# A change to a kernel

A Trainium2 kernel in raw Bass. Each change is traced through the code before it is run; then its result is given, and at the end why.

## The inputs

From the reference program:

~~~python
D_MODEL = 1024
BATCH = 1
SEQ = 256
DEPTH = 1
HEAD_DIM = 64
HEADS_PER_GROUP = 4
ATTN_GROUPS = ((128, 1), (512, 4), (2048, 16))
N_ATTN_HEADS = HEADS_PER_GROUP * len(ATTN_GROUPS)
ATTN_WIDTH = N_ATTN_HEADS * HEAD_DIM
KEYS_PER_QUERY = ATTN_GROUPS[0][0] // ATTN_GROUPS[0][1] + 1
MAX_WINDOW = max(w for w, _ in ATTN_GROUPS)
Q_BLOCK = 128
NEG_INF = -1e30
CONV_CH = 512
CONV_WIDTH = 31
N_BRANCHES = 2
IN_COLS = 2 * CONV_CH + 3 * ATTN_WIDTH + N_BRANCHES * D_MODEL
REL_BUCKETS = 32
REL_MAX_DISTANCE = 2048
PEER_HEADS = 8
PEER_N_KEYS = 128
PEER_N_EXPERTS = PEER_N_KEYS * PEER_N_KEYS
PEER_KEY_DIM = 256
PEER_TOPK = 16
TOKEN_CHUNK = 128
EPS = 1e-6
kernel_name = "hybrid_conv_dilattn_peer_block"
_drawn_inputs = setup_inputs
def setup_inputs(seed: int = 0) -> dict:
    key = jax.random.key(seed)
    ks = jax.random.split(key, 20)
    f32 = jnp.float32
    nrm = lambda k, shape, s: jax.random.normal(k, shape, f32) * s
    L, D = DEPTH, D_MODEL
    return {
        "x": nrm(ks[0], (BATCH, SEQ, D), 1.0),
        "w_in": nrm(ks[1], (L, D, IN_COLS), D ** -0.5),
        "conv_b_glu": nrm(ks[2], (L, 2 * CONV_CH), 0.02),
        "conv_dw_w": nrm(ks[3], (L, CONV_WIDTH, 1, CONV_CH), CONV_WIDTH ** -0.5),
        "conv_dw_b": nrm(ks[4], (L, CONV_CH), 0.02),
        "conv_ln_g": 1.0 + nrm(ks[5], (L, CONV_CH), 0.02),
        "conv_ln_b": nrm(ks[6], (L, CONV_CH), 0.02),
        "conv_w_proj": nrm(ks[7], (L, CONV_CH, D), CONV_CH ** -0.5),
        "conv_b_proj": nrm(ks[8], (L, D), 0.02),
        "q_norm_g": 1.0 + nrm(ks[9], (L, HEAD_DIM), 0.02),
        "k_norm_g": 1.0 + nrm(ks[10], (L, HEAD_DIM), 0.02),
        "rel_bias": nrm(ks[11], (REL_BUCKETS, N_ATTN_HEADS), 0.5),
        "attn_w_proj": nrm(ks[12], (L, ATTN_WIDTH, D), ATTN_WIDTH ** -0.5),
        "mix_w_out": nrm(ks[13], (L, D, D), D ** -0.5),
        "norm1_g": 1.0 + nrm(ks[14], (L, D), 0.02),
        "norm2_g": 1.0 + nrm(ks[15], (L, D), 0.02),
        "peer_w_q": nrm(ks[16], (L, D, PEER_HEADS * PEER_KEY_DIM), D ** -0.5),
        "peer_sub_keys": nrm(ks[17], (L, PEER_HEADS, 2, PEER_N_KEYS, PEER_KEY_DIM // 2), (PEER_KEY_DIM // 2) ** -0.5),
        "peer_u": nrm(ks[18], (L, PEER_N_EXPERTS, D), D ** -0.5),
        "peer_v": nrm(ks[19], (L, PEER_N_EXPERTS, D), 0.5),
    }
def setup_inputs(seed=0):
    import zlib
    import numpy as np
    out = dict(_drawn_inputs(seed))
    spreads = {}
    factors = {'q_norm_g': 5.217, 'k_norm_g': 6.511}
    for name, (base, spread) in spreads.items():
        noise = np.random.default_rng([zlib.crc32(name.encode()), seed]).standard_normal(out[name].shape)
        drawn = base * np.exp(spread * noise) if base else spread * noise
        out[name] = __import__('jax').numpy.asarray(drawn.astype(out[name].dtype))
    for name, factor in factors.items():
        out[name] = (out[name] * factor).astype(out[name].dtype)
    return out
~~~

## The kernel

This version passes the check below. Parts that the changes do not touch are left out, as marked.

~~~python
from contextlib import ExitStack
import numpy as np
import concourse.bass as bass
from concourse import mybir
F32 = mybir.dt.float32
F32R = mybir.dt.float32r
U32 = mybir.dt.uint32
F16 = mybir.dt.float16
ALU = mybir.AluOpType
ACT = mybir.ActivationFunctionType
AX = mybir.AxisListType
P = 128
D = 1024
T = 256
KB = D // P
TC = T // P
CONV_CH, TAPS = 512, 31
CB = CONV_CH // P
HEADS, HD = 12, 64
SLOTS, GROUPS = 4, 3
AW = HEADS * HD
AB = AW // P
WINDOWS = ((128, 1), (512, 4), (2048, 16))
BUCKETS, MAX_DISTANCE = 32, 2048
PH, NK, TOPK = 8, 128, 16
HALVES = 2 * PH
EPS = 1e-6
NEG = -1e30
LOWEST = -3.0e38
BW = 384
T_GLU, T_QK, T_V, T_GATE = 0, 8, 20, 26
T_CONV, T_ATT, T_MIX, T_WQ = 42, 46, 52, 60
N_FRONT = 76
N_U = N_V = NK
RING = 4
LEAD = 3
CHUNK_STEPS = PH // 2 + 9
TOP_TILES = 48
EXP_TILE = 52
PICK_TILE = 60
HALF = NK // 2
GATE_SCALE = 2.0 ** 15
WARM_UP = 12
G_SHARED = N_FRONT + HALF + LEAD
TOK = 8
QUAD = 4
GROUPS_N = T // TOK
BIAS_AT = {1: (7, 8, 9), 2: (10, 11)}
QSS_AT, KSS_AT, KB_AT = 15, 20, 22
SCORES_AT = {24: (0, 1), 25: (2, 3), 26: (4, 5), 27: (6,), 28: (7,), 29: (8,), 30: (9,), 31: (10,), 32: (11,)}
LNSUM_AT, LNVAR_AT = 37, 40
WEIGHTS_AT = 35
TAPS_AT = {}
# ... lines 54 to 89 left out
        last = AB * b + AB - 1
# ... lines 91 to 95 left out
ORDER = jobs_in_order()
STEP_OF_JOB = {job: i + 1 for i, (job, _) in enumerate(ORDER) if job}
STEP_OF_TILE = {tile: i + 1 for i, (_, tile) in enumerate(ORDER) if tile is not None}
FRONT_STEPS = len(ORDER)
N_SC = 2 * HALVES // 4
JOBS = [job for job, _ in ORDER if job] + [("sc", j) for j in range(N_SC)]
_first_pT, _mix = JOBS.index(("pT", 0)), JOBS.index(("mix", 0))
BANK_OF = {job: i % 6 if i < _first_pT else (i - _first_pT) % 8 if i < _mix else 4 + (i - _mix + 2) % 4
           for i, job in enumerate(JOBS)}
BY_DVE = ("kb", "score", "lnsum", "o", "conv", "attn", "mix")
def freed_by_dve(job):
    return job[0] in BY_DVE or (job[0] in ("glu", "pT") and job[1] % 2 == 1)
FREED = {}
# ... lines 109 to 112 left out
QUADS = [(0, 2), (1, 3), (4, 6), (5, 7), (8, 10), (9, 11)]
C_N1, C_N2, C_GLU, C_DW, C_DWB = 0, 8, 16, 24, 24 + CB * TAPS
C_LNG = C_DWB + CB
C_LNB = C_LNG + CB
C_BP = C_LNB + CB
C_QG = C_BP + KB
C_KG = C_QG + 1
N_COLS = C_KG + 1
def hybrid_block(nc, x_t, front, cols, rel_bias, onehot, sub_keys, u_tiles, v_tiles, out):
    toeplitz = nc.dram_tensor("toeplitz", (HEADS, P * BW), F32, kind="Internal").ap()
    with ExitStack() as ctx:
        def sb(name, shape, dt=F32, stack=ctx):
            return stack.enter_context(nc.sbuf_tensor(name, shape, dt))
        def sem(name):
            return ctx.enter_context(nc.semaphore(name))
        bank = [ctx.enter_context(nc.psum_tensor(f"bank{i}", [P, 512], F32)) for i in range(8)]
        raw = sb("raw", [P, RING, D])
        hi = sb("hi", [P, RING, D], F32R)
        lo = sb("lo", [P, RING, D], F32R)
        nrm_hi = sb("nrm_hi", [P, KB, T], F32R)
        nrm_lo = sb("nrm_lo", [P, KB, T], F32R)
        ident = sb("ident", [P, P])
        iota = sb("iota", [P, TOPK])
        inner = ExitStack()
        def tmp(name, shape, dt=F32):
            return sb(name, shape, dt, inner)
# ... lines 139 to 165 left out
        iota_nk = sb("iota_nk", [P, NK, QUAD], F16)
        keys = sb("keys", [P, 2, T], F16)
        parts = sb("parts", [P, T // QUAD, 2, QUAD], F16)
        ohA = sb("ohA", [P, 2, TOK // QUAD, NK, QUAD], F16)
        eqB = sb("eqB", [P, 2, TOK // QUAD, HALF, QUAD], F16)
        ohB = sb("ohB", [P, 2, TOK // QUAD, 2, HALF, QUAD], F16)
        p3 = prob[:, :].rearrange("p (h n) -> p h n", n=BW)
        qT = prob[:, 0:HALVES * T].rearrange("p (u t) -> p u t", t=T)
# ... lines 174 to 178 left out
        def part(t0, n):
            return act[:, t0:t0 + n, :].rearrange("p a t -> p (a t)")
        S = part(112, 16).rearrange("p (u n) -> p u n", n=NK)
# ... lines 182 to 195 left out
        pickf = part(81, 4).rearrange("p (a t) -> p a t", a=4)
# ... lines 197 to 204 left out
        pe_step = sem("pe_step")
        act_evac, dve_evac = sem("act_evac"), sem("dve_evac")
        const = sem("const")
# ... lines 208 to 220 left out
        merged, m_hi, m_lo = sem("merged"), sem("m_hi"), sem("m_lo")
        chain = sem("chain")
        sc_ready = sem("sc_ready")
        gelu_done = sem("gelu_done")
        top_done, gexp, gate_ready, pick_T, pick_ready = [sem(s) for s in (
            "top_done", "gexp", "gate_ready", "pick_T", "pick_ready")]
        second, spread, gate_mm, gated = sem("second"), sem("spread"), sem("gate_mm"), sem("gated")
        a_hi, a_lo = sem("a_hi"), sem("a_lo")
        y_began, y_first = sem("y_began"), sem("y_first")
        y_dve, y_act = sem("y_dve"), sem("y_act")
        def wait(eng, s, value):
            if not isinstance(value, int) or value > 0:
                eng.wait_ge(s, value)
        def freed(eng, job):
            wait(eng, dve_evac if freed_by_dve(job) else act_evac, FREED[job])
        def job_done(eng, job):
            eng.wait_ge(pe_step, STEP_OF_JOB[job])
        def step_of(base, it, j):
            if isinstance(it, int) and base + 4 * it + j < N_FRONT:
                return STEP_OF_TILE[base + 4 * it + j]
            return it * 4 + (FRONT_STEPS + base + j - N_FRONT + 1)
        def slot_of(base, j):
            return (base + j) % RING
        def uses(base, it, j):
            return it + ((base + j) // RING + 1)
        def wait_raw(eng, base, it, j):
            eng.wait_ge(raw_in[slot_of(base, j)], uses(base, it, j) * 16)
        def split_hi(act_e, base, it, j):
            s = slot_of(base, j)
            wait_raw(act_e, base, it, j)
            if not (isinstance(it, int) and base + 4 * it + j < RING):
                wait(act_e, pe_step, step_of(base - 4, it, j))
            act_e.copy(hi[:, s, :], raw[:, s, :]).then_inc(hi_ready, 1)
        def by_dve(base, j):
            if U0 + LEAD <= base + j < G_SHARED:
                return False
            return slot_of(base, j) == 3 or (base + j >= G_SHARED and slot_of(base, j) == 1)
        def wait_lo(eng, base, it, j):
            eng.wait_ge(lo_ready[slot_of(base, j)], uses(base, it, j))
        def split_lo(eng, base, it, j):
            s = slot_of(base, j)
            eng.wait_ge(hi_ready, it * 4 + (base + j + 1))
            eng.tensor_tensor(lo[:, s, :], raw[:, s, :], hi[:, s, :].bitcast(F32), ALU.subtract)\
               .then_inc(lo_ready[s], 1)
        def copy_pT(eng, copy, h):
            job_done(eng, ("pT", h))
            if h >= 4:
                job_done(eng, ("o", (h - 4) // 2))
            copy(pT[:, h % 4, :, :], bank[BANK_OF[("pT", h)]][:, 0:3 * P].rearrange("p (a n) -> p a n", a=3))\
                .then_inc(dve_evac if freed_by_dve(("pT", h)) else act_evac, 1)
        U0, V0 = N_FRONT, N_FRONT + N_U
        S_U, S_V = FRONT_STEPS, FRONT_STEPS + N_U
        block = ctx.enter_context(nc.Block())
        @block.sync
# ... lines 275 to 280 left out
            def load(src, base, it, j):
                if not (isinstance(it, int) and base + 4 * it + j < RING):
                    wait_lo(sp, base - 4, it, j)
                sp.dma_start(raw[:, slot_of(base, j), :], src).then_inc(raw_in[slot_of(base, j)], 16)
# ... lines 285 to 311 left out
        def _(pool):
            pool.memset(relx[BUCKETS:BUCKETS + 1, :], NEG).then_inc(const, 1)
            pool.wait_ge(const, 1)
            pool.memset(ones[:, :], 1.0).then_inc(const, 1)
# ... lines 316 to 326 left out
            def lo_of(g):
                if not by_dve(g, 0):
                    split_lo(pool, g, 0, 0)
# ... lines 330 to 341 left out
        def _(a):
            def split_norm(k, round_):
                a.wait_ge(normed, KB * round_ + k + 1)
                a.copy(nrm_hi[:, k, :], sq[:, k, :]).then_inc(nhi, 1)
            def bias_rows(h):
                job_done(a, ("bias", h))
                a.copy(p3[:, h, :], bank[BANK_OF[("bias", h)]][:, 0:BW]).then_inc(act_evac, 1)
# ... lines 349 to 365 left out
            def exp_of(s):
                c, pair = divmod(s, len(QUADS))
                w = P * (c + 1)
                a.wait_ge(score_max, s + 1)
                for h in QUADS[pair]:
                    pr = p3[:, h, c * P:c * P + w]
                    col = c * HEADS + h
                    a.activation(pr, pr, ACT.Exp, bias=negm[:, col:col + 1],
                                 accum_out=lsum[:, col:col + 1]).then_inc(exps, 1)
# ... lines 375 to 431 left out
            def gate_sigmoid(i):
                freed(a, ("gate", 2 * KB - 1))
                a.activation(gsig[:, 4 * i:4 * i + 4, :], gsig[:, 4 * i:4 * i + 4, :], ACT.Sigmoid)\
                 .then_inc(gates_ready, 1)
            def copy_o(b):
                job_done(a, ("o", b))
                a.copy(o_hi[:, b, :], bank[BANK_OF[("o", b)]][:, 0:T]).then_inc(o_hi_ready, 1)
            for b in range(AB):
                copy_pT(a, a.copy, 2 * b)
# ... lines 441 to 448 left out
                if b == 2:
                    a.wait_ge(silu, CB)
                    a.copy(cu_hi[:, :, :], acc[:, :, :]).then_inc(cu_h, 1)
            copy_o(AB - 1)
            for n in range(T_CONV, T_ATT):
                gate_sigmoid(n - T_CONV)
                split_hi(a, n + LEAD, 0, 0)
            for b in range(KB):
# ... lines 457 to 459 left out
                if b == 0:
                    job_done(a, ("gate", 2 * KB - 1))
                a.copy(nrm_hi[:, b, :], gsig[:, b, :]).then_inc(m_hi, 1)
            for b in range(KB):
                split_hi(a, T_MIX + b + LEAD, 0, 0)
# ... lines 465 to 471 left out
            for u in range(HALVES):
                split_hi(a, T_WQ + u + LEAD, 0, 0)
                job_done(a, ("wq", u))
                a.copy(qT[:, u, :], bank[BANK_OF[("wq", u)]][:, 0:T]).then_inc(act_evac, 1)
            for j in range(N_SC):
                a.wait_ge(sc_ready, j + 1)
                a.copy(S[:, 4 * j:4 * j + 4, :], bank[BANK_OF[("sc", j)]][:, :].rearrange(
                    "p (u n) -> p u n", n=NK)).then_inc(act_evac, 1)
            def gelu(base_i, it, j):
                a.wait_ge(pe_step, it * 4 + (S_U + base_i + j + 1))
                a.activation(act[:, it * 4 + (base_i + j), :], bank[4 + j % 2][:, 0:T], ACT.Gelu).then_inc(gelu_done, 1)
            a.preload_act_table(ACT.Gelu)
            with a.Fori(0, EXP_TILE // RING) as it:
                for j in range(RING):
                    split_hi(a, U0 + LEAD, it, j)
                    gelu(0, it, j)
            a.wait_ge(top_done, 1)
            a.activation(ex[:, :], ex[:, :], ACT.Exp).then_inc(gexp, 1)
            a.preload_act_table(ACT.Gelu)
            with a.Fori(EXP_TILE // RING, HALF // RING) as it:
                for j in range(RING):
                    split_hi(a, U0 + LEAD, it, j)
                    gelu(0, it, j)
            a.wait_ge(pick_ready, 2)
            with a.Fori(0, HALF // RING) as it:
                for j in range(RING):
                    split_hi(a, U0 + HALF + LEAD, it, j)
                    gelu(HALF, it, j)
            def a_split(base_i, it, j):
                wait(a, pe_step, it * 4 + (S_V + base_i + j - 3))
                a.copy(nrm_hi[:, (base_i + j) % RING, :], act[:, it * 4 + (base_i + j), :]).then_inc(a_hi, 1)
            a.wait_ge(pe_step, S_V)
            for half in range(2):
                a.wait_ge(gated, GROUPS_N * (half + 1))
                a_split(HALF * half, 0, 0)
                with a.Fori(0, HALF // RING - 1) as it:
# ... lines 508 to 515 left out
            a.wait_ge(y_first, 1)
            a.copy(yout[:, 512:D], bank[1][:, :]).then_inc(y_act, 1)
            a.wait_ge(pe_step, S_V + N_V)
            a.copy(yout[:, D + 512:2 * D], bank[3][:, :]).then_inc(y_act, 1)
        @block.vector
        def _(dve):
            links = [0]
            def link(ins):
                links[0] += 1
                ins.then_inc(chain, 1)
                dve.wait_ge(chain, links[0])
            def lo_of(g):
                if by_dve(g, 0):
                    split_lo(dve, g, 0, 0)
            def normalise(gain, round_):
                def lower(k):
                    dve.wait_ge(nhi, KB * round_ + k + 1)
                    dve.tensor_tensor(nrm_lo[:, k, :], sq[:, k, :], nrm_hi[:, k, :].bitcast(F32), ALU.subtract)\
                       .then_inc(nlo, 1)
                link(dve.reciprocal(rs[:, 0, 0:T], rs[:, 0, 0:T]))
                for k in range(KB):
                    dve.scalar_tensor_tensor(out=sq[:, k, :], in0=resid[:, k, :], scalar=prm[:, gain + k:gain + k + 1],
                                             in1=rs[:, 0, 0:T], op0=ALU.mult, op1=ALU.mult).then_inc(normed, 1)
                    if k:
                        lower(k - 1)
                lower(KB - 1)
# ... lines 542 to 556 left out
            def glu(b):
                job_done(dve, ("glu", 2 * b + 1))
                freed(dve, ("glu", 2 * b))
                dve.scalar_tensor_tensor(out=u_pad[:, b, TAPS - 1:], in0=bank[BANK_OF[("glu", 2 * b + 1)]][:, 0:T],
                                         scalar=prm[:, C_GLU + b:C_GLU + b + 1], in1=sig[:, b, :],
                                         op0=ALU.add, op1=ALU.mult).then_inc(dve_evac, 1)
# ... lines 563 to 576 left out
            def k_norm(i):
                two = qk[:, AB + 2 * i:AB + 2 * i + 2, :].rearrange("p a t -> p (a t)")
                job_done(dve, ("kb", i))
                if i == 0:
                    dve.wait_ge(gains_ready, 1)
                dve.scalar_tensor_tensor(out=two, in0=two, scalar=gains[:, 0:1], in1=bank[BANK_OF[("kb", i)]][:, :],
                                         op0=ALU.mult, op1=ALU.mult).then_inc(dve_evac, 1)
# ... lines 584 to 599 left out
            def group_weights():
                dve.wait_ge(lns, 1)
                link(dve.tensor_tensor(lse[:, :], lnl[:, :], negm[:, :], ALU.subtract))
                lse4 = lse[:, :].rearrange("p (c g s) -> p c s g", c=TC, g=GROUPS)
                for c in range(TC):
                    link(dve.tensor_reduce(gmax[:, c * SLOTS:(c + 1) * SLOTS], lse4[:, c], AX.X, ALU.max))
                for c in range(TC):
                    l3 = lse[:, c * HEADS:(c + 1) * HEADS].rearrange("p (g s) -> p g s", g=GROUPS)
                    m3 = gmax[:, c * SLOTS:(c + 1) * SLOTS].unsqueeze(1).broadcast_to([P, GROUPS, SLOTS])
                    dve.tensor_tensor(l3, l3, m3, ALU.subtract).then_inc(wexp, 1)
            def group_factors():
                dve.wait_ge(lns, 2)
                ew4 = ew[:, :].rearrange("p (c g s) -> p c s g", c=TC, g=GROUPS)
                for c in range(TC):
                    link(dve.tensor_reduce(gsum[:, c * SLOTS:(c + 1) * SLOTS], ew4[:, c], AX.X, ALU.add))
                for c in range(TC):
                    z3 = zz[:, c * HEADS:(c + 1) * HEADS].rearrange("p (g s) -> p g s", g=GROUPS)
                    l3 = lsum[:, c * HEADS:(c + 1) * HEADS].rearrange("p (g s) -> p g s", g=GROUPS)
                    g3 = gsum[:, c * SLOTS:(c + 1) * SLOTS].unsqueeze(1).broadcast_to([P, GROUPS, SLOTS])
                    link(dve.tensor_tensor(z3, l3, g3, ALU.mult))
                link(dve.reciprocal(fac[:, :], zz[:, :]))
                link(dve.tensor_tensor(fac[:, :], fac[:, :], ew[:, :], ALU.mult))
            def scale_probs(h):
                for c in range(TC):
                    pr = p3[:, h, c * P:(c + 1) * P + c * P]
                    col = c * HEADS + h
                    dve.tensor_scalar(pr, pr, fac[:, col:col + 1], None, ALU.mult).then_inc(scaled, 1)
# ... lines 627 to 665 left out
            def low_o(b):
                dve.wait_ge(o_hi_ready, b + 1)
                dve.tensor_tensor(o_lo[:, b, :], bank[BANK_OF[("o", b)]][:, 0:T], o_hi[:, b, :].bitcast(F32),
                                  ALU.subtract).then_inc(dve_evac, 1)
# ... lines 670 to 734 left out
            def candidates(c):
                t3 = topv[:, c * HALVES:(c + 1) * HALVES, :]
                link(dve.tensor_tensor(cand[:, :, :].rearrange("p h (a b) -> p h a b", a=TOPK),
                                       t3[:, 0::2, :].unsqueeze(3).broadcast_to([P, PH, TOPK, TOPK]),
                                       t3[:, 1::2, :].unsqueeze(2).broadcast_to([P, PH, TOPK, TOPK]), ALU.add))
            def lookup(c, w, stage):
# ... lines 741 to 750 left out
                else:
                    link(dve.tensor_reduce(sel[:, w, c, :], e3, AX.X, ALU.add))
            def top_step(i):
                if i < HALVES:
                    if i % 2 == 0:
                        freed(dve, ("sc", i // 2))
                    top16([(topv[:, u, :], topi[:, u, :], S[:, u, :]) for u in (2 * i, 2 * i + 1)])
                elif i == HALVES:
                    link(dve.tensor_copy(topf[:, :, :], topi[:, :, :]))
                else:
                    c, r = divmod(i - HALVES - 1, CHUNK_STEPS)
                    both = slice(c * P, (c + 1) * P)
                    if r == 0:
                        candidates(c)
                    elif r <= PH // 2:
                        heads = (2 * r - 2, 2 * r - 1)
                        top16([(bestv[:, c * PH + h, :], besti[:, (c * PH + h) * TOPK:(c * PH + h + 1) * TOPK],
                                cand[:, h, :]) for h in heads])
                    elif r == PH // 2 + 1:
                        link(dve.tensor_scalar(bc1[:, both], besti[:, both], 4, None, ALU.logical_shift_right))
                        link(dve.tensor_scalar(bc2[:, both], besti[:, both], 15, None, ALU.bitwise_and))
                        link(dve.tensor_copy(cf1[:, both], bc1[:, both]))
                        link(dve.tensor_copy(cf2[:, both], bc2[:, both]))
                    elif r < PH // 2 + 8:
                        lookup(c, *divmod(r - PH // 2 - 2, 3))
                    else:
                        b3 = bestv[:, c * PH:(c + 1) * PH, :]
                        x3 = ex[:, both].rearrange("p (u k) -> p u k", k=TOPK)
                        ins = dve.tensor_tensor(x3, b3, b3[:, :, 0:1].broadcast_to([P, PH, TOPK]), ALU.subtract)
                        if c:
                            ins.then_inc(top_done, 1)
                        else:
                            link(ins)
            def softmax_gates():
                dve.wait_ge(gexp, 1)
                e3 = ex[:, :].rearrange("p (u k) -> p u k", k=TOPK)
                link(dve.tensor_reduce(zs[:, 0, :], e3, AX.X, ALU.add))
                link(dve.reciprocal(zs[:, 1, :], zs[:, 0, :]))
                dve.tensor_tensor(gate[:, :, :].rearrange("p c (u k) -> p (c u) k", k=TOPK), e3,
                                  zs[:, 1, :].unsqueeze(2).broadcast_to([P, TC * PH, TOPK]), ALU.mult)\
                   .then_inc(gate_ready, 1)
            weights = [21] * HALVES + [10] + TC * ([23] + [35] * (PH // 2) + [8] + [23] * 6 + [3])
            tile_of = [int(TOP_TILES * sum(weights[:n]) / sum(weights)) for n in range(len(weights))]
            for i in range(HALF):
                for n, tile in enumerate(tile_of):
                    if tile == i:
                        top_step(n)
                if i == EXP_TILE + 2:
                    softmax_gates()
            dve.wait_ge(pick_T, 1)
            dve.tensor_copy(keys[:, :, :], bank[6][:, :].rearrange("p (a t) -> p a t", a=2)).then_inc(pick_ready, 1)
            dve.wait_ge(pick_T, 2)
            link(dve.tensor_scalar(pickf[:, 0, :], bank[7][:, 0:T], GATE_SCALE, None, ALU.mult))
            picked = pickf[:, 0, :].rearrange("p (a b) -> p a b", b=QUAD)
            link(dve.tensor_copy(parts[:, :, 0, :], picked))
            dve.tensor_tensor(parts[:, :, 1, :], picked, parts[:, :, 0, :], ALU.subtract).then_inc(pick_ready, 1)
            dve.wait_ge(pick_ready, 2)
            dve.wait_ge(const, 10)
            def one_hots(half, it, g):
                n = it * 2 + (half * GROUPS_N + g)
                t = bass.ds(it * (2 * TOK) + g * TOK, TOK)
                wait(dve, gate_mm, n - 1)
                def at(x, m):
                    return x.rearrange("p (a b) -> p a b", b=QUAD).unsqueeze(2).broadcast_to([P, TOK // QUAD, m, QUAD])
                def every_pair(x, m):
                    return x.unsqueeze(1).broadcast_to([P, TOK // QUAD, m, QUAD])
                dve.tensor_tensor(eqB[:, g % 2], every_pair(iota_nk[:, half * HALF:(half + 1) * HALF, :], HALF),
                                  at(keys[:, 1, t], HALF), ALU.is_equal).then_inc(second, 1)
                dve.tensor_tensor(ohA[:, g % 2], every_pair(iota_nk[:, :, :], NK), at(keys[:, 0, t], NK),
                                  ALU.is_equal).then_inc(spread, 1)
                dve.wait_ge(second, n + 1)
                two = bass.ds(it * (2 * TOK // QUAD) + g * (TOK // QUAD), TOK // QUAD)
                dve.tensor_tensor(
                    ohB[:, g % 2].rearrange("p a i n b -> p (a i) n b"),
                    eqB[:, g % 2].unsqueeze(2).broadcast_to([P, TOK // QUAD, 2, HALF, QUAD]),
                    parts[:, two, :, :].rearrange("p a i b -> p (a i) b").unsqueeze(2)
                    .broadcast_to([P, 2 * TOK // QUAD, HALF, QUAD]), ALU.mult).then_inc(spread, 1)
            def multiply(half, it, g):
                n = it * 2 + (half * GROUPS_N + g)
                wait(dve, gate_mm, n + 1)
                av = act[:, half * HALF:(half + 1) * HALF, bass.ds(it * (2 * TOK) + g * TOK, TOK)]
                gv = bank[6 + g][:, 0:TOK * HALF].rearrange("p (q n) -> p n q", q=TOK)
                dve.scalar_tensor_tensor(out=av, in0=gv, scalar=1.0 / GATE_SCALE, in1=av, op0=ALU.mult, op1=ALU.mult)\
                   .then_inc(gated, 1)
            def low_part(base_i, it, j):
                dve.wait_ge(a_hi, it * 4 + (base_i + j + 1))
                s = (base_i + j) % RING
                dve.tensor_tensor(nrm_lo[:, s, :], act[:, it * 4 + (base_i + j), :], nrm_hi[:, s, :].bitcast(F32),
                                  ALU.subtract).then_inc(a_lo, 1)
            def gate_body(half, it, first=False, last=False):
                base = U0 + HALF if half == 0 else V0
                for j in range(RING):
                    if j == 0 and first:
                        dve.wait_ge(gelu_done, HALF * (half + 1))
                    if half == 1 and not (last and j == RING - 1):
                        low_part(1, it, j)
                    if j % 2 == 0:
                        multiply(half, it, j // 2)
                    elif not last:
                        one_hots(half, it, 2 + j // 2)
                    if by_dve(base + LEAD, j):
                        split_lo(dve, base + LEAD, it, j)
            for half in range(2):
                one_hots(half, 0, 0)
                one_hots(half, 0, 1)
                if half == 1:
                    low_part(0, 0, 0)
                gate_body(half, 0, first=True)
                with dve.Fori(1, HALF // RING - 1) as it:
                    gate_body(half, it)
                gate_body(half, HALF // RING - 1, last=True)
            low_part(HALF, 0, 0)
            with dve.Fori(0, HALF // RING - 1) as it:
                for j in range(RING):
# ... lines 865 to 872 left out
            dve.tensor_copy(yout[:, 0:512], bank[0][:, :]).then_inc(y_dve, 1)
            dve.wait_ge(pe_step, S_V + N_V)
            dve.tensor_copy(yout[:, D:D + 512], bank[2][:, :]).then_inc(y_dve, 1)
        @block.tensor
        def _(pe):
            done = [0]
            def step(ins):
                done[0] += 1
                ins.then_inc(pe_step, 1)
            def start(job):
                before = [other for other in JOBS[:JOBS.index(job)] if BANK_OF[other] == BANK_OF[job]]
                if before:
                    freed(pe, before[-1])
                return bank[BANK_OF[job]]
            def product(dst, s, units, vec_hi, vec_lo, base, it, j, first=True, last=True):
                wait_lo(pe, base, it, j)
                n = len(units)
                for i, (u, k) in enumerate(units):
                    for p_, (w_, x_) in enumerate(((hi, vec_hi), (hi, vec_lo), (lo, vec_hi))):
                        ins = pe.matmul(dst, w_[:, s, u * P:(u + 1) * P], x_[:, k, :],
                                        start=first and i == 0 and p_ == 0, stop=last and i == n - 1 and p_ == 2)
                return ins
            def full(n, job):
                b = start(job)
                return product(b[:, 0:T], n % RING, [(k, k) for k in range(KB)], nrm_hi, nrm_lo, n, 0, 0)
            def bias_row(h):
                b = start(("bias", h))
                step(pe.matmul(b[:, 0:BW], relb[:, h, :], oneh[:, h // SLOTS, :], start=True, stop=True))
            pe.wait_ge(const, 2)
            for _ in range(WARM_UP):
                pe.matmul(bank[5][:, 0:P], ones[:, :], ones[:, :], start=True, stop=True)
# ... lines 904 to 913 left out
            def two_tiles(jobs, tiles, parts_ready):
                banks = [start(job) for job in jobs]
                for k in range(KB):
                    parts_ready(k)
                    for b, n in zip(banks, tiles):
                        ins = product(b[:, 0:T], n % RING, [(k, k)], nrm_hi, nrm_lo, n, 0, 0,
                                      first=k == 0, last=k == KB - 1)
                        if k == KB - 1:
                            step(ins)
            def norm_ready(round_):
                def wait_k(k):
                    pe.wait_ge(nlo, KB * round_ + k + 1)
                return wait_k
            def q_sums():
                b = start(("qss",))
                pe.wait_ge(qk_sq, AB)
                for c in range(TC):
                    for i in range(AB):
                        col = c * HEADS + 2 * i
                        ins = pe.matmul(b[:, col:col + 2], sq[:, i, c * P:(c + 1) * P], kmask[:, HEADS - 2:HEADS],
                                        start=c == 0 and i == 0, stop=True, skip_group_check=True)
                step(ins)
            def k_sums():
                b = start(("kss",))
                pe.wait_ge(qk_sq, 2 * AB)
                for i in range(AB):
                    ins = pe.matmul(b[0:HEADS, 0:T], kmask[:, HEADS - 2 - 2 * i:2 * HEADS - 2 - 2 * i],
                                    sq[:, (AB + i) % KB, :], start=i == 0, stop=i == AB - 1)
                step(ins)
            def spread_k(i):
                b = start(("kb", i))
                pe.wait_ge(rk_ready, 2)
                for r in range(2):
                    ins = pe.matmul(b[:, r * T:(r + 1) * T], ksel[:, 2 * i + r, :], rk,
                                    start=r == 0, stop=True, skip_group_check=True)
                step(ins)
# ... lines 950 to 962 left out
            def scores(s):
                c, pair = divmod(s, len(QUADS))
                w = P * (c + 1)
                b = start(("score", s))
                freed(pe, ("kb", AB // 2 - 1))
                for r, h in enumerate(QUADS[pair]):
                    rows = slice((h % 2) * HD, (h % 2 + 1) * HD)
                    ins = pe.matmul(b[:, r * w:(r + 1) * w], qk[rows, h // 2, c * P:(c + 1) * P],
                                    qk[rows, AB + h // 2, 0:w], start=r == 0, stop=True, skip_group_check=True)
                step(ins)
# ... lines 973 to 1008 left out
            def turn(h):
                b = start(("pT", h))
                pe.wait_ge(scaled, 2 * h + 2)
                pe.wait_ge(const, 8)
                for r in range(3):
                    ins = pe.transpose(b[:, r * P:(r + 1) * P], p3[:, h, r * P:(r + 1) * P], ident[:, :])
                step(ins)
            freed(pe, ("v", AB // 2 - 1))
            def attend(bl):
                b = start(("o", bl))
                for r in range(2):
                    h = 2 * bl + r
                    freed(pe, ("pT", h))
                    dst = b[r * HD:(r + 1) * HD, 0:T]
                    vv = [v[:, c, h * HD:(h + 1) * HD] for c in range(TC)]
                    pe.matmul(dst[:, 0:P], vv[0], pT[:, h % 4, 0, :], start=True, stop=True, skip_group_check=True)
                    pe.matmul(dst[:, P:T], vv[0], pT[:, h % 4, 1, :], start=True, stop=False, skip_group_check=True)
                    ins = pe.matmul(dst[:, P:T], vv[1], pT[:, h % 4, 2, :], start=False, stop=True,
                                    skip_group_check=True)
                step(ins)
# ... lines 1029 to 1075 left out
                    ins = pe.matmul(b[:, r * NK:(r + 1) * NK], qT[:, u, c * P:(c + 1) * P], skT[:, u, :],
                                    start=r == 0, stop=True, skip_group_check=True)
                ins.then_inc(sc_ready, 1)
            for job in JOBS[-4:]:
                if BANK_OF[job] < 6:
                    freed(pe, job)
            def u_tile(base_i, it, j):
                wait(pe, gelu_done, it * 4 + (base_i + j - 1))
                ins = product(bank[4 + j % 2][:, 0:T], j, [(k, k) for k in range(KB)], nrm_hi, nrm_lo, U0 + base_i, it, j)
                ins.then_inc(pe_step, 1)
            def gates(half, it, g):
                n = it * 2 + (half * GROUPS_N + g)
                pe.wait_ge(spread, n * 2 + 2)
                for q in range(TOK):
                    for i in range(2):
                        ins = pe.matmul(bank[6 + g][:, q * HALF:(q + 1) * HALF], ohA[:, g, q // QUAD, :, q % QUAD],
                                        ohB[:, g, q // QUAD, i, :, q % QUAD], start=i == 0, stop=i == 1, skip_group_check=True)
                ins.then_inc(gate_mm, 1)
            for j in range(RING):
                u_tile(0, 0, j)
            with pe.Fori(1, PICK_TILE // RING) as it:
                for j in range(RING):
                    u_tile(0, it, j)
            freed(pe, ("sc", N_SC - 1))
            pe.wait_ge(top_done, 1)
            for w in range(2):
                for c in range(TC):
                    ins = pe.transpose(bank[6][:, w * T + c * P:w * T + (c + 1) * P], sel[:, w, c, :], ident[:, :])
            ins.then_inc(pick_T, 1)
            pe.wait_ge(gate_ready, 1)
            for c in range(TC):
                ins = pe.transpose(bank[7][:, c * P:(c + 1) * P], gate[:, c, :], ident[:, :])
            ins.then_inc(pick_T, 1)
            with pe.Fori(PICK_TILE // RING, HALF // RING) as it:
                for j in range(RING):
                    u_tile(0, it, j)
            def u_and_gates(it):
                for j in range(RING):
                    if j % 2 == 0:
                        gates(0, it, j // 2)
                    u_tile(HALF, it, j)
            u_and_gates(0)
            with pe.Fori(1, HALF // RING) as it:
                u_and_gates(it)
            def v_tile(base_i, it, j, stop=False):
                wait_lo(pe, V0 + base_i, it, j)
                pe.wait_ge(a_hi, it * 4 + (base_i + j + 1))
                for c in range(TC):
                    for a_, v_ in ((nrm_hi, hi), (nrm_hi, lo), (nrm_lo, hi)):
                        if c == 0 and a_ is nrm_lo:
                            pe.wait_ge(a_lo, it * 4 + (base_i + j + 1))
                        for half in range(2):
                            ins = pe.matmul(bank[2 * c + half][:, :], a_[:, j, c * P:(c + 1) * P],
                                            v_[:, j, half * 512:(half + 1) * 512],
                                            start=False, stop=stop and a_ is nrm_lo, skip_group_check=True)
                    if stop and c == 0:
                        ins.then_inc(y_first, 1)
                ins.then_inc(pe_step, 1)
            def v_and_gates(it):
                for j in range(RING):
                    if j % 2 == 0:
                        gates(1, it, j // 2)
                    v_tile(0, it, j)
# ... lines 1139 to 1146 left out
def bucket_rows():
    n = 255 - np.arange(BW)
    exact = BUCKETS // 2
    nf = np.maximum(n, 1).astype(np.float32)
    large = exact + (np.log(nf / np.float32(exact)) / np.float32(np.log(MAX_DISTANCE / exact))
                     * np.float32(BUCKETS - exact)).astype(np.int32)
    bucket = np.where(n < exact, n, np.minimum(large, BUCKETS - 1))
    rows = np.zeros((BUCKETS + 1, GROUPS, BW), np.float32)
    for g, (window, dilation) in enumerate(WINDOWS):
        valid = (n >= 0) & (n <= window) & (n % dilation == 0)
        rows[np.where(valid, bucket, BUCKETS), g, np.arange(BW)] = 1.0
    return rows
def kernel(**inputs):
# ... lines 1160 to 1162 left out
    def tiles(w, blocks):
        k = w.shape[0] // P
        return w.reshape(k, P, -1, P).transpose(2, 0, 1, 3)[blocks].reshape(-1, 8, P, P)\
                .transpose(0, 2, 1, 3).reshape(-1, P, 8 * P)
# ... lines 1167 to 1180 left out
    def col(x):
        return x.reshape(-1, P).T
    cols = np.concatenate([
# ... lines 1184 to 1186 left out
        np.tile(a["q_norm_g"][0], 2)[:, None], np.tile(a["k_norm_g"][0], 2)[:, None],
# ... lines 1188 to 1200 left out
    args = [nc.dram_tensor(k, x.shape, mybir.dt.from_np(x.dtype), kind="ExternalInput").ap()
            for k, x in arrays.items()]
    y = nc.dram_tensor("y", (TC, P, D), F32, kind="ExternalOutput").ap()
# ... lines 1204 to 1207 left out
~~~

## The check

Each version is built for the chip and then run in the instruction-level simulator with its race detector on. The run must end, and the outputs must be finite and agree with the reference within bounds. A version can fail by a data race, a semaphore race, a deadlock, NaN or inf, wrong values, a read of memory that it has not written, or a refusal by the build. The simulator fills memory that was never written with NaN and refuses most reads of bytes that still belong to an earlier tile.

## Change 1, to the kernel above

~~~diff
--- before.py
+++ after.py
@@ -41,6 +41,7 @@
 HALF = NK // 2
 GATE_SCALE = 2.0 ** 15
 WARM_UP = 12
+FOUR_BANKS = 56
 G_SHARED = N_FRONT + HALF + LEAD
 TOK = 8
 QUAD = 4
@@ -129,8 +130,8 @@
         raw = sb("raw", [P, RING, D])
         hi = sb("hi", [P, RING, D], F32R)
         lo = sb("lo", [P, RING, D], F32R)
-        nrm_hi = sb("nrm_hi", [P, KB, T], F32R)
-        nrm_lo = sb("nrm_lo", [P, KB, T], F32R)
+        nrm = sb("nrm", [P, KB, 2, T], F32R)
+        nrm_hi, nrm_lo = nrm[:, :, 0, :], nrm[:, :, 1, :]
         ident = sb("ident", [P, P])
         iota = sb("iota", [P, TOPK])
         inner = ExitStack()
@@ -221,7 +222,7 @@
         merged, m_hi, m_lo = sem("merged"), sem("m_hi"), sem("m_lo")
         chain = sem("chain")
         sc_ready = sem("sc_ready")
-        gelu_done = sem("gelu_done")
+        crossed, added, gelu_done = sem("crossed"), sem("added"), sem("gelu_done")
         top_done, gexp, gate_ready, pick_T, pick_ready = [sem(s) for s in (
             "top_done", "gexp", "gate_ready", "pick_T", "pick_ready")]
         second, spread, gate_mm, gated = sem("second"), sem("spread"), sem("gate_mm"), sem("gated")
@@ -268,6 +269,8 @@
                 job_done(eng, ("o", (h - 4) // 2))
             copy(pT[:, h % 4, :, :], bank[BANK_OF[("pT", h)]][:, 0:3 * P].rearrange("p (a n) -> p a n", a=3))\
                 .then_inc(dve_evac if freed_by_dve(("pT", h)) else act_evac, 1)
+        def u_bank(i):
+            return 4 + i % (4 if i < FOUR_BANKS else 2)
         U0, V0 = N_FRONT, N_FRONT + N_U
         S_U, S_V = FRONT_STEPS, FRONT_STEPS + N_U
         block = ctx.enter_context(nc.Block())
@@ -477,26 +480,34 @@
                 a.wait_ge(sc_ready, j + 1)
                 a.copy(S[:, 4 * j:4 * j + 4, :], bank[BANK_OF[("sc", j)]][:, :].rearrange(
                     "p (u n) -> p u n", n=NK)).then_inc(act_evac, 1)
+            def copy_cross(base_i, it, j, b):
+                a.wait_ge(pe_step, it * 4 + (S_U + base_i + j + 1))
+                a.copy(act[:, it * 4 + (base_i + j), :], bank[b][:, T:2 * T]).then_inc(crossed, 1)
             def gelu(base_i, it, j):
-                a.wait_ge(pe_step, it * 4 + (S_U + base_i + j + 1))
-                a.activation(act[:, it * 4 + (base_i + j), :], bank[4 + j % 2][:, 0:T], ACT.Gelu).then_inc(gelu_done, 1)
+                cell = act[:, it * 4 + (base_i + j), :]
+                a.wait_ge(added, it * 4 + (base_i + j + 1))
+                a.activation(cell, cell, ACT.Gelu).then_inc(gelu_done, 1)
+            def key_round(base_i, it, b_of, first=False):
+                for j in range(RING):
+                    copy_cross(base_i, it, j, b_of(j))
+                    if not (first and j == 0):
+                        gelu(base_i - 1, it, j)
+                    split_hi(a, U0 + base_i + LEAD, it, j)
             a.preload_act_table(ACT.Gelu)
-            with a.Fori(0, EXP_TILE // RING) as it:
-                for j in range(RING):
-                    split_hi(a, U0 + LEAD, it, j)
-                    gelu(0, it, j)
+            key_round(0, 0, lambda j: 4 + j, first=True)
+            with a.Fori(1, EXP_TILE // RING) as it:
+                key_round(0, it, lambda j: 4 + j)
             a.wait_ge(top_done, 1)
             a.activation(ex[:, :], ex[:, :], ACT.Exp).then_inc(gexp, 1)
             a.preload_act_table(ACT.Gelu)
-            with a.Fori(EXP_TILE // RING, HALF // RING) as it:
-                for j in range(RING):
-                    split_hi(a, U0 + LEAD, it, j)
-                    gelu(0, it, j)
+            with a.Fori(EXP_TILE // RING, FOUR_BANKS // RING) as it:
+                key_round(0, it, lambda j: 4 + j)
+            with a.Fori(FOUR_BANKS // RING, HALF // RING) as it:
+                key_round(0, it, lambda j: 4 + j % 2)
             a.wait_ge(pick_ready, 2)
             with a.Fori(0, HALF // RING) as it:
-                for j in range(RING):
-                    split_hi(a, U0 + HALF + LEAD, it, j)
-                    gelu(HALF, it, j)
+                key_round(HALF, it, lambda j: 4 + j % 2)
+            gelu(NK - 1, 0, 0)
             def a_split(base_i, it, j):
                 wait(a, pe_step, it * 4 + (S_V + base_i + j - 3))
                 a.copy(nrm_hi[:, (base_i + j) % RING, :], act[:, it * 4 + (base_i + j), :]).then_inc(a_hi, 1)
@@ -791,35 +802,37 @@
                    .then_inc(gate_ready, 1)
             weights = [21] * HALVES + [10] + TC * ([23] + [35] * (PH // 2) + [8] + [23] * 6 + [3])
             tile_of = [int(TOP_TILES * sum(weights[:n]) / sum(weights)) for n in range(len(weights))]
-            for i in range(HALF):
-                for n, tile in enumerate(tile_of):
-                    if tile == i:
-                        top_step(n)
-                if i == EXP_TILE + 2:
-                    softmax_gates()
-            dve.wait_ge(pick_T, 1)
-            dve.tensor_copy(keys[:, :, :], bank[6][:, :].rearrange("p (a t) -> p a t", a=2)).then_inc(pick_ready, 1)
-            dve.wait_ge(pick_T, 2)
-            link(dve.tensor_scalar(pickf[:, 0, :], bank[7][:, 0:T], GATE_SCALE, None, ALU.mult))
-            picked = pickf[:, 0, :].rearrange("p (a b) -> p a b", b=QUAD)
-            link(dve.tensor_copy(parts[:, :, 0, :], picked))
-            dve.tensor_tensor(parts[:, :, 1, :], picked, parts[:, :, 0, :], ALU.subtract).then_inc(pick_ready, 1)
-            dve.wait_ge(pick_ready, 2)
-            dve.wait_ge(const, 10)
-            def one_hots(half, it, g):
+            def add_halves(base_i, it, j, b):
+                cell = act[:, it * 4 + (base_i + j), :]
+                dve.wait_ge(crossed, it * 4 + (base_i + j + 1))
+                dve.tensor_tensor(cell, bank[b][:, 0:T], cell, ALU.add)\
+                   .then_inc(added, 1)
+            def picked_keys():
+                dve.wait_ge(pick_T, 1)
+                dve.tensor_copy(keys[:, :, :], bank[6][:, :].rearrange("p (a t) -> p a t", a=2)).then_inc(pick_ready, 1)
+                dve.wait_ge(pick_T, 2)
+                link(dve.tensor_scalar(pickf[:, 0, :], bank[7][:, 0:T], GATE_SCALE, None, ALU.mult))
+                picked = pickf[:, 0, :].rearrange("p (a b) -> p a b", b=QUAD)
+                link(dve.tensor_copy(parts[:, :, 0, :], picked))
+                dve.tensor_tensor(parts[:, :, 1, :], picked, parts[:, :, 0, :], ALU.subtract).then_inc(pick_ready, 1)
+                dve.wait_ge(pick_ready, 2)
+                dve.wait_ge(const, 10)
+            def at(x, m):
+                return x.rearrange("p (a b) -> p a b", b=QUAD).unsqueeze(2).broadcast_to([P, TOK // QUAD, m, QUAD])
+            def every_quad(x, m):
+                return x.unsqueeze(1).broadcast_to([P, TOK // QUAD, m, QUAD])
+            def compare(half, it, g):
                 n = it * 2 + (half * GROUPS_N + g)
                 t = bass.ds(it * (2 * TOK) + g * TOK, TOK)
                 wait(dve, gate_mm, n - 1)
-                def at(x, m):
-                    return x.rearrange("p (a b) -> p a b", b=QUAD).unsqueeze(2).broadcast_to([P, TOK // QUAD, m, QUAD])
-                def every_pair(x, m):
-                    return x.unsqueeze(1).broadcast_to([P, TOK // QUAD, m, QUAD])
-                dve.tensor_tensor(eqB[:, g % 2], every_pair(iota_nk[:, half * HALF:(half + 1) * HALF, :], HALF),
+                dve.tensor_tensor(eqB[:, g % 2], every_quad(iota_nk[:, half * HALF:(half + 1) * HALF, :], HALF),
                                   at(keys[:, 1, t], HALF), ALU.is_equal).then_inc(second, 1)
-                dve.tensor_tensor(ohA[:, g % 2], every_pair(iota_nk[:, :, :], NK), at(keys[:, 0, t], NK),
+                dve.tensor_tensor(ohA[:, g % 2], every_quad(iota_nk[:, :, :], NK), at(keys[:, 0, t], NK),
                                   ALU.is_equal).then_inc(spread, 1)
+            def weigh(half, it, g):
+                n = it * 2 + (half * GROUPS_N + g)
+                two = bass.ds(it * (2 * TOK // QUAD) + g * (TOK // QUAD), TOK // QUAD)
                 dve.wait_ge(second, n + 1)
-                two = bass.ds(it * (2 * TOK // QUAD) + g * (TOK // QUAD), TOK // QUAD)
                 dve.tensor_tensor(
                     ohB[:, g % 2].rearrange("p a i n b -> p (a i) n b"),
                     eqB[:, g % 2].unsqueeze(2).broadcast_to([P, TOK // QUAD, 2, HALF, QUAD]),
@@ -837,28 +850,58 @@
                 s = (base_i + j) % RING
                 dve.tensor_tensor(nrm_lo[:, s, :], act[:, it * 4 + (base_i + j), :], nrm_hi[:, s, :].bitcast(F32),
                                   ALU.subtract).then_inc(a_lo, 1)
-            def gate_body(half, it, first=False, last=False):
-                base = U0 + HALF if half == 0 else V0
+            def key_body(it, first=False, last=False):
+                base = U0 + HALF
                 for j in range(RING):
                     if j == 0 and first:
-                        dve.wait_ge(gelu_done, HALF * (half + 1))
-                    if half == 1 and not (last and j == RING - 1):
+                        dve.wait_ge(gelu_done, HALF)
+                    if j % 2 == 0:
+                        multiply(0, it, j // 2)
+                        if not last:
+                            compare(0, it, 2 + j // 2)
+                    else:
+                        if not last:
+                            weigh(0, it, 2 + j // 2)
+                        if by_dve(base + LEAD, j):
+                            split_lo(dve, base + LEAD, it, j)
+                    add_halves(HALF, it, j, 4 + j % 2)
+            def value_body(it, first=False, last=False):
+                for j in range(RING):
+                    if j == 0 and first:
+                        dve.wait_ge(gelu_done, NK)
+                    if not (last and j == RING - 1):
                         low_part(1, it, j)
                     if j % 2 == 0:
-                        multiply(half, it, j // 2)
+                        multiply(1, it, j // 2)
                     elif not last:
-                        one_hots(half, it, 2 + j // 2)
-                    if by_dve(base + LEAD, j):
-                        split_lo(dve, base + LEAD, it, j)
-            for half in range(2):
-                one_hots(half, 0, 0)
-                one_hots(half, 0, 1)
-                if half == 1:
-                    low_part(0, 0, 0)
-                gate_body(half, 0, first=True)
-                with dve.Fori(1, HALF // RING - 1) as it:
-                    gate_body(half, it)
-                gate_body(half, HALF // RING - 1, last=True)
+                        compare(1, it, 2 + j // 2)
+                        weigh(1, it, 2 + j // 2)
+                    if by_dve(V0 + LEAD, j):
+                        split_lo(dve, V0 + LEAD, it, j)
+            for i in range(HALF):
+                for n, tile in enumerate(tile_of):
+                    if tile == i:
+                        top_step(n)
+                if i == EXP_TILE + 2:
+                    softmax_gates()
+                if i == PICK_TILE + 1:
+                    picked_keys()
+                if i > PICK_TILE + 1:
+                    compare(0, 0, i - PICK_TILE - 2)
+                    weigh(0, 0, i - PICK_TILE - 2)
+                add_halves(0, 0, i, u_bank(i))
+            key_body(0, first=True)
+            with dve.Fori(1, HALF // RING - 1) as it:
+                key_body(it)
+            key_body(HALF // RING - 1, last=True)
+            for g in range(2):
+                compare(1, 0, g)
+                weigh(1, 0, g)
+            low_part(0, 0, 0)
+            value_body(0, first=True)
+            with dve.Fori(1, HALF // RING - 1) as it:
+                value_body(it)
+            value_body(HALF // RING - 1, last=True)
             low_part(HALF, 0, 0)
             with dve.Fori(0, HALF // RING - 1) as it:
                 for j in range(RING):
@@ -1076,12 +1119,16 @@
                     ins = pe.matmul(b[:, r * NK:(r + 1) * NK], qT[:, u, c * P:(c + 1) * P], skT[:, u, :],
                                     start=r == 0, stop=True, skip_group_check=True)
                 ins.then_inc(sc_ready, 1)
-            for job in JOBS[-4:]:
-                if BANK_OF[job] < 6:
-                    freed(pe, job)
-            def u_tile(base_i, it, j):
-                wait(pe, gelu_done, it * 4 + (base_i + j - 1))
-                ins = product(bank[4 + j % 2][:, 0:T], j, [(k, k) for k in range(KB)], nrm_hi, nrm_lo, U0 + base_i, it, j)
+            def u_tile(base_i, it, j, b, apart):
+                i = it * 4 + (base_i + j)
+                wait(pe, added, i + 1 - apart)
+                wait_lo(pe, U0 + base_i, it, j)
+                for k in range(KB):
+                    unit = slice(k * P, (k + 1) * P)
+                    pe.matmul(bank[b][:, :], hi[:, j, unit], nrm[:, k, :, :].rearrange("p a t -> p (a t)"),
+                              start=k == 0, stop=False, skip_group_check=True)
+                    ins = pe.matmul(bank[b][:, 0:T], lo[:, j, unit], nrm_hi[:, k, :],
+                                    start=False, stop=k == KB - 1, skip_group_check=True)
                 ins.then_inc(pe_step, 1)
             def gates(half, it, g):
                 n = it * 2 + (half * GROUPS_N + g)
@@ -1092,10 +1139,14 @@
                                         ohB[:, g, q // QUAD, i, :, q % QUAD], start=i == 0, stop=i == 1, skip_group_check=True)
                 ins.then_inc(gate_mm, 1)
             for j in range(RING):
-                u_tile(0, 0, j)
-            with pe.Fori(1, PICK_TILE // RING) as it:
+                freed(pe, [job for job in JOBS[-4:] if BANK_OF[job] == 4 + j][0])
+                u_tile(0, 0, j, 4 + j, 4)
+            with pe.Fori(1, FOUR_BANKS // RING) as it:
                 for j in range(RING):
-                    u_tile(0, it, j)
+                    u_tile(0, it, j, 4 + j, 4)
+            with pe.Fori(FOUR_BANKS // RING, PICK_TILE // RING) as it:
+                for j in range(RING):
+                    u_tile(0, it, j, 4 + j % 2, 2)
             freed(pe, ("sc", N_SC - 1))
             pe.wait_ge(top_done, 1)
             for w in range(2):
@@ -1108,12 +1159,12 @@
             ins.then_inc(pick_T, 1)
             with pe.Fori(PICK_TILE // RING, HALF // RING) as it:
                 for j in range(RING):
-                    u_tile(0, it, j)
+                    u_tile(0, it, j, 4 + j % 2, 2)
             def u_and_gates(it):
                 for j in range(RING):
                     if j % 2 == 0:
                         gates(0, it, j // 2)
-                    u_tile(HALF, it, j)
+                    u_tile(HALF, it, j, 4 + j % 2, 2)
             u_and_gates(0)
             with pe.Fori(1, HALF // RING) as it:
                 u_and_gates(it)
~~~

### Trace

1. The diff, in order.
 - Constant `FOUR_BANKS = 56`.
 - `nrm` [P, KB, 2, T] F32R replaces `nrm_hi` and `nrm_lo`, which become strided views of it.
 - New semaphores `crossed` and `added`; `u_bank(i)` gives bank 4 + i % 4 below 56, else 4 + i % 2.
 - ScalarE: `copy_cross` moves columns T:2T of the bank into `act`; `gelu` works in place after `added`; `key_round` runs copy, gelu of the previous tile, `split_hi`.
 - VectorE: `add_halves`, `picked_keys` at i = 61, `one_hots` cut into `compare` and `weigh`, `gate_body` cut into `key_body` and `value_body`.
 - TensorE: `u_tile` issues two matmuls per k instead of three, waits on `added`, and takes banks 4 to 7, then 4 and 5.

2. Layout. The two old tensors held 2·KB·T floats per partition, and `nrm` holds the same number, so there is no growth. `nrm[:, k, :, :]` flattened as "p (a t)" is 512 contiguous elements, hi then lo, which is at most the 512-column moving limit and exactly one 2 KiB bank of output.

3. Arithmetic. `hi` times [hi|lo] puts hi·hi in 0:T and hi·lo in T:2T. `lo` times `nrm_hi` adds to 0:T. Does accumulation hold? The k = 0 wide matmul has `start=True` and covers the whole bank; every later one has `start=False`. The Trainium skill's PSUM page says a first_mm matmul clears the bits of the bank, sets those of its own columns, and later ones add where they are set. Columns T:2T never receive `stop=True`, but the same page says last_mm behaves as 0x0. The three products sum correctly through `copy_cross` and `add_halves`.

4. Operands of `add_halves`. One input is PSUM (`bank[b][:, 0:T]`), the other is SBUF `cell`, output SBUF fp32. Only one tensor input is from PSUM, so it is legal. `cell` is written by `copy_cross` and `crossed` is awaited at i + 1. `gelu` waits `added` at i + 1. The in-place chain is closed.

5. Bank reuse. Tile 0 takes bank 4 after `freed` of the `sc` job in bank 4, and likewise banks 5 to 7; `4 + (i - _mix + 2) % 4` makes the last four jobs' banks distinct. Tile 4 waits `added` ≥ 1, so bank 4 was read by both ScalarE (before `crossed`) and VectorE. Tile 56 on bank 4 waits 55, tile 52 being the last user. Tile 58 waits 57, covering tile 56. The transposes into banks 6 and 7 follow tile 59, which waited `added` ≥ 58, so tiles 54 and 55 are done. No conflict.

6. Is there a cycle at the exp section? ScalarE ends `copy_cross` 51 and `gelu` 50, then waits `top_done`. The last `top_step` lies at or below i = 48 on VectorE, whose `add_halves` before it need only `crossed` ≤ 48. `softmax_gates` at 54 waits `gexp`, issued once `gelu(50)` sees `added` 51. `picked_keys` at 61 waits `pick_T` 2, which TensorE gives after tile 59 and `gate_ready`. All of it progresses.

7. One-hots of group 0 and 1: `compare` and `weigh` run at i = 62 and 63 with n = 0 and 1, giving `spread` 4. `gates(0, 0, 0)` waits 2 and runs; tile 64 waits `added` ≥ 63. `copy_cross` 64 then `gelu(63)` gives `gelu_done` 64, which `key_body` awaits. That opens.

8. Raw/hi/lo ring. Tiles U0 to U0+2 (76 to 78) are split in the `wq` loop, up to T_WQ + 15 + 3 = 78. `split_hi` of tile 79 + j now follows `copy_cross` j, and TensorE tile j + 3 needs it later, so moving it after the copy makes no cycle.

9. Who writes `lo` in the second half? `G_SHARED` = 76 + 64 + 3 = 143. `by_dve` is False for 79 to 142; from 143 it is True for slots 3 and 1. In `key_body`, `base = U0 + HALF` = 140 and `base + LEAD` = 143:
 - j = 0: 143 % 4 = 3, True.
 - j = 1: 144 % 4 = 0, False.
 - j = 2: 145 % 4 = 1, True.
 - j = 3: 146 % 4 = 2, False.
 The new code asks `if by_dve(base + LEAD, j):` inside the `else:` branch of `if j % 2 == 0:`, so only for j = 1 and 3. Both answers are False. `split_lo` is therefore never emitted by `key_body`, in the first trip, the loop or the last trip. The removed `gate_body` asked at every j, and emitted it at 0 and 2.

10. Could another engine supply it? Pool's `lo_of` says `if not by_dve(g, 0)`; some of its later lines are left out, but the diff does not alter them. In the version before, VectorE raised `lo_ready[3]` for tile 143 and the passing waits counted one split per use, so unchanged Pool code does not also do that one. ScalarE only writes `hi`. The VectorE loop over i = 0 to 63 holds no `split_lo` either.

11. Following it. `lo_ready[3]` gets one increment for each of tiles 3, 7, ..., 139: 35 in all. TensorE reaches `u_tile(HALF, 0, 3, ...)`, i = 67, tile 143, and executes `wait_lo(pe, 140, 0, 3)`: slot 3, `uses` = 143 // 4 + 1 = 36. It waits for 36 with 35 present. Tiles 140 to 142 are Pool's (below 143), so tiles 64 to 66 pass.

12. The others then stop. ScalarE's `copy_cross` of tile 67 waits `pe_step` S_U + 68. VectorE's `add_halves(HALF, 0, 3, 5)` waits `crossed` ≥ 68. The load of tile 147 into slot 3 waits `lo_ready[3]` for tile 143 as well. Even were VectorE to move on, no printed line on it before `value_body` raises `lo_ready[3]`, and by then the count would be for tile 207. Nothing can release TensorE.

13. Remaining places. `value_body` asks `by_dve(V0 + LEAD, j)` at every j: 207 % 4 = 3, so j = 0 and 2, correctly emitted. `low_part(0, 0, 0)` waits `a_hi` ≥ 1, which follows `pe_step` S_V, so `nrm` is not overwritten early. `weigh` at odd j follows the `compare` of the preceding even j with the same g and waits `second` ≥ n + 1. These hold, though the value phase is not reached.

14. Weighing. Up to tile 66 the PSUM reuse, the in-place chain and the ring orders close, and no race or illegal operand appears in the printed lines. The missing `lo` split for tiles 143, 145 and so on is certain on every schedule, and it starves a semaphore rather than exposing stale data, because TensorE waits for it. The forecast is a hang at the fourth key tile of the second half.

Verdict before the run: it deadlocks (chance of passing: 2 in 100).

### Result

The version deadlocked.

~~~text
DeadlockException: Deadlock detected!
simulate(): machine quiescent with 39 timeline(s) still parked — deadlock:
  core 0 I-2955: parked on SemWait { wait: SyncWait { sync_type: semaphore, id: 151, ant_name: Some("crossed"), wait_mode: sem_ge_imm, wait_value: Some(68), wait_reg: None }, receive_overhead_ns: 7 }
  core 0 I-512: parked on SemWait { wait: SyncWait { sync_type: semaphore, id: 112, ant_name: Some("hi_ready"), wait_mode: sem_ge_reg, wait_value: None, wait_reg: Some("Pool_tmp_509") }, receive_overhead_ns: 35 }
  core 0 I-6203: parked on SemWait { wait: SyncWait { sync_type: semaphore, id: 116, ant_name: Some("lo_ready3"), wait_mode: sem_ge_imm, wait_value: Some(36), wait_reg: None }, receive_overhead_ns: 29 }
[cut]
~~~

## Trying a fix

Step 9 found it: `key_body` asks `by_dve` only at odd j, so it never splits tiles 143, 145 and so on. Hence `lo_ready3` is parked at 36 and `crossed` at 68, as steps 11 and 12 count. The question has to be asked at every j.

~~~diff
--- before.py
+++ after.py
@@ -863,6 +863,6 @@
                         if not last:
                             weigh(0, it, 2 + j // 2)
-                        if by_dve(base + LEAD, j):
-                            split_lo(dve, base + LEAD, it, j)
+                    if by_dve(base + LEAD, j):
+                        split_lo(dve, base + LEAD, it, j)
                     add_halves(HALF, it, j, 4 + j % 2)
             def value_body(it, first=False, last=False):
~~~

At j = 0 and 2 VectorE now splits slots 3 and 1, 32 tiles from 143 to 205. The new risk is a cycle, since `split_lo` stands before `add_halves` of the same j. Its `hi_ready` follows `copy_cross` of that tile and `gelu` of the previous one, whose `added` is already given, so none closes. The value phase has not been reached before and may still hide a fault, but its printed waits close. Chance of passing: 88 in 100.

The patched version passed the check.

The pass confirms that asking at every j releases tile 143 and those behind it, and that the value phase, which the failing run never reached, ends with outputs within bounds. It cures the fault and adds no wait beyond those inside `split_lo`. `value_body` already asked at every j, so it needed no mend. The patched version was not run on a chip.

## Why change 1 failed

The deciding rule comes from the code: a `wait_ge` with no increment left to meet it never ends. Before the change `gate_body` asked `if by_dve(base + LEAD, j):` at the level of the loop, outside the parity branches. A chip would hang as well; the Trainium skill's hang page names an unsatisfiable semaphore wait as a usual cause.

The trace in hindsight. Steps 9, 11 and 12 decided it, and they hold. Step 10 rested partly on left-out Pool lines, inferring from the passing version that Pool does not also split tile 143; the stall in the failing run settles that. That run got as far as tile 143, which bears out the absence of a cycle in steps 6 to 8. The value phase in step 13 was reached only by the patched version, which passed, so its waits close in the simulator.

To carry over. When a loop body is regrouped by a test on its index, such as its parity, evaluate every guarded call in it for each index, with the real base offset, and compare the emitted increments with the count its waiters need.
